# A change to a kernel

A Trainium2 kernel in raw Bass. Each change is traced through the code before it is run; then its result is given, and at the end why.

## The inputs

From the reference program:

~~~python
D_MODEL = 2048
BATCH = 1
SEQ = 256
DEPTH = 1
D_MIX = D_MODEL
D_CONV = D_MIX // 2
CONV_HEADS = 16
D_POOL = D_MIX - D_CONV
POOL_WINDOWS = (2, 4, 8, 16)
N_POOL_GROUPS = len(POOL_WINDOWS)
POOL_GROUP_DIM = D_POOL // N_POOL_GROUPS
CONV_WIDTH = 3
D_IN_PROJ = 3 * D_CONV + D_POOL
D_FF = 4 * D_MODEL
EPS = 1e-6
kernel_name = "hybrid_shortconv_pool_sqrelu_trunk"
_drawn_inputs = setup_inputs
def setup_inputs(seed: int = 0) -> dict:
    key = jax.random.key(seed)
    ks = jax.random.split(key, 12)
    f32 = jnp.float32
    x = jax.random.normal(ks[0], (BATCH, SEQ, D_MODEL), f32)
    w_in = jax.random.normal(ks[1], (DEPTH, D_MODEL, D_IN_PROJ), f32) * D_MODEL ** -0.5
    conv_w = jax.random.normal(ks[2], (DEPTH, CONV_WIDTH, D_CONV), f32) * CONV_WIDTH ** -0.5
    pool_w = jax.random.normal(ks[3], (DEPTH, N_POOL_GROUPS, POOL_GROUP_DIM, POOL_GROUP_DIM), f32) * POOL_GROUP_DIM ** -0.5
    pool_scale = 1.0 + 0.1 * jax.random.normal(ks[4], (DEPTH, D_POOL), f32)
    w_out = jax.random.normal(ks[5], (DEPTH, D_MIX, D_MODEL), f32) * D_MIX ** -0.5
    norm_mix = 1.0 + 0.05 * jax.random.normal(ks[6], (DEPTH, D_MODEL), f32)
    norm_mlp = 1.0 + 0.05 * jax.random.normal(ks[7], (DEPTH, D_MODEL), f32)
    w_up = jax.random.normal(ks[8], (DEPTH, D_MODEL, D_FF), f32) * D_MODEL ** -0.5
    w_down = jax.random.normal(ks[9], (DEPTH, D_FF, D_MODEL), f32) * D_FF ** -0.5
    norm_final = 1.0 + 0.05 * jax.random.normal(ks[10], (D_MODEL,), f32)
    return {"x": x, "w_in": w_in, "conv_w": conv_w, "pool_w": pool_w, "pool_scale": pool_scale,
            "w_out": w_out, "norm_mix": norm_mix, "norm_mlp": norm_mlp, "w_up": w_up,
            "w_down": w_down, "norm_final": norm_final}
def setup_inputs(seed=0):
    import zlib
    import numpy as np
    out = dict(_drawn_inputs(seed))
    spreads = {}
    factors = {}
    for name, (base, spread) in spreads.items():
        noise = np.random.default_rng([zlib.crc32(name.encode()), seed]).standard_normal(out[name].shape)
        drawn = base * np.exp(spread * noise) if base else spread * noise
        out[name] = __import__('jax').numpy.asarray(drawn.astype(out[name].dtype))
    for name, factor in factors.items():
        out[name] = (out[name] * factor).astype(out[name].dtype)
    return out
~~~

## The kernel

This version passes the check below. Parts that the changes do not touch are left out, as marked.

~~~python
import concourse.bass as bass
from concourse import mybir
from contextlib import ExitStack
import numpy as np
D = 2048
S = 256
P = 128
D_CONV = D_POOL = D // 2
WINDOWS = (2, 4, 8, 16)
GROUP = D_POOL // len(WINDOWS)
D_FF = 4 * D
EPS = 1e-6
KT = D // P
NT = 4
BLOCK_COLS = NT * P
CHUNKS = 4
CK = KT // CHUNKS
CHUNK_W = CK * BLOCK_COLS
IN_BLOCKS = (3 * D_CONV + D_POOL) // BLOCK_COLS
OUT_BLOCKS = D // BLOCK_COLS
FIRST_OUT = IN_BLOCKS
W_UP = FIRST_OUT + OUT_BLOCKS
UPS = D_FF // BLOCK_COLS
LEAD = 2
SEVENS = UPS - 1
SLICES = UPS // 2
OUT_UNITS = 2
OUT_ITEMS = 22
FIRST_UP = FIRST_OUT + 6
SKIPPED = CHUNKS * FIRST_UP - CHUNKS * FIRST_OUT - OUT_ITEMS
FIRST_ITEM = CHUNKS * FIRST_UP
PLAINS = 4
PLAIN_OF = ((0, 0), (1, 0), (0, 1), (1, 1))
PLAIN_RAW = (0, 1, 0, 0)
PLAIN_BANK = (0, 2)
def item_order():
    order = [("up", t, c) for t in range(LEAD) for c in range(CHUNKS)]
    for t in range(LEAD, UPS):
        d = t - LEAD
        order.append(("up", t, 0))
        if d == 0:
            order.append(("s7_t3", 0))
        order += [("a11_b11", d), ("up", t, 1), ("n6_t2", d), ("a12_b21", d), ("up", t, 2)]
        if d + 1 < SEVENS:
            order.append(("s7_t3", d + 1))
        order += [("s5_t1", d), ("up", t, 3), ("a22_t4", d), ("n3_b22", d)]
    d = SEVENS - 1
    return order + [("plain", 0), ("a11_b11", d), ("plain", 1), ("n6_t2", d), ("plain", 2),
                    ("s5_t1", d), ("a12_b21", d), ("n3_b22", d), ("plain", 3), ("a22_t4", d)]
ITEM = {name: FIRST_ITEM + i for i, name in enumerate(item_order())}
def out_order():
    return [(name, o) for o in range(OUT_UNITS)
            for name in ("s7_t3", "a11_b11", "a_n0", "n6_t2", "a12_b21", "a_n1", "s5_t1", "a22_t4",
                         "b_n0", "n3_b22", "b_n1")]
OUT = {name: CHUNKS * FIRST_OUT + i for i, name in enumerate(out_order())}
S7, A11, N6, S5, A12, N3, A22, A21 = range(8)
QUADS = 7
POOL_JOBS = 2
HALVES = S // P
IN_CROSSES = IN_BLOCKS + POOL_JOBS
POOL_AFTER = 6
PAD = max(WINDOWS) // 2
# ... lines 63 to 73 left out
def build(nc, x_t, x_rows, w_stream, w_quads, pool_w, params, g_final, out):
# ... lines 75 to 77 left out
    with ctx:
        def sb(name, shape, dt=F32):
            return ctx.enter_context(nc.sbuf_tensor(name, shape, dt))
        def sem(name):
            return ctx.enter_context(nc.semaphore(name))
        w_raw = sb("w_raw", [P, CHUNKS, CHUNK_W])
        w_hi = sb("w_hi", [P, CHUNKS, CHUNK_W], F32R)
        w_lo = sb("w_lo", [P, CHUNKS, CHUNK_W], F32R)
        x = sb("x", [P, HALVES, D])
        act_a = sb("act_a", [P, KT, 2 * S], F32R)
        act_b = sb("act_b", [P, KT, 2 * S], F32R)
        mix_mem = sb("mix_mem", [P, (KT // 2) * (PAD + S) + (KT // 2) * (2 + S)])
        win = sb("win", [P, 2, 2, PAD + S])
        cross = sb("cross", [P, NT, S])
        val = sb("val", [P, NT, S])
        first = sb("first", [P, S + PARAMS])
        inv_rms, prm = first[:, 0:S], first[:, S:S + PARAMS]
        ones = sb("ones", [P, P])
# ... lines 96 to 101 stand in the diff
        conv = v
        u = mix_mem[:, u_at:].rearrange("p (k s) -> p k s", k=KT // 2)
        pool_raw = mix_mem[:, u_at:u_at + CHUNK_W]
        x_feat = mix_mem[:, 0:KT * S].rearrange("p (k s) -> p k s", k=KT)
        g_row = mix_mem[:, D:2 * D]
        sums = (mix_mem[:, 0:CHUNK_W], mix_mem[:, CHUNK_W:2 * CHUNK_W])
        quads = act_b[:, :, :].rearrange("p (g a) s -> p g (a s)", g=8)\
                              .rearrange("p g (k s) -> p g k s", k=CK)
        sums_out = (mix_mem[:, u_at:u_at + CHUNK_W], mix_mem[:, 0:CHUNK_W])
# ... lines 111 to 114 left out
        def junk(t):
            return cross[:, 2 * t:2 * t + 2, :]
        def junk_wide(t):
            return act_b[:, 4 * t:4 * t + 4, :]
        diag = inv_rms[:, :].rearrange("p (t s) -> p t s", t=HALVES)
        tok_mean, tok_root, tok_inv, tok_tmp, tok_sum = (tok[:, i, :] for i in range(5))
# ... lines 121 to 131 left out
        chunk_used = sem("chunk_used")
# ... lines 133 to 139 left out
        x_rows_loaded = [sem(f"x_rows_loaded{t}") for t in range(HALVES)]
        ssq_ready = sem("ssq_ready")
        ssq_summed = sem("ssq_summed")
        mean_ready = sem("mean_ready")
        root_ready = sem("root_ready")
        newton = sem("newton")
        r_ready = sem("r_ready")
# ... lines 147 to 161 left out
        t1_added = sem("t1_added")
        t2_added = sem("t2_added")
        t3_added = [sem(f"t3_added{e}") for e in range(2)]
        t4_added = sem("t4_added")
        squared = sem("squared")
        part_ready = sem("part_ready")
        quad_hi_ready = sem("quad_hi_ready")
        quad_ready = sem("quad_ready")
        folded = sem("folded")
# ... lines 171 to 176 stand in the diff
        gated = sem("gated")
        taps = sem("taps")
        window_step = sem("window_step")
        diff_ready = sem("diff_ready")
        diff_hi = sem("diff_hi")
        diff_act = sem("diff_act")
        pool_hi_ready = sem("pool_hi_ready")
        pool_w_ready = sem("pool_w_ready")
        pool_done = sem("pool_done")
# ... lines 186 to 191 left out
        def bank_halves(parity, half):
            return ps[:, NT * parity:NT * parity + NT, half * S:(half + 1) * S]
        def turned_tile(j, i):
            at = S * (i % 2)
            return ps[:, row_bank(j) + i // 2, at:at + S]
        def row_bank(j):
            return NT + 2 * (j % 2)
        def quad_hi_of(g):
            return quads[:, g, :, 0:P]
        def quad_lo_of(g):
            return quads[:, g, :, P:2 * P]
        def quad_count(s, g):
            if s == SLICES - 1:
                return QUADS * s + {S7: 1, A11: 2, A21: 3, A12: 4, A22: 5, N6: 6, S5: 7, N3: 8}[g]
            return QUADS * s + g + 1
        def fold_count(d, term):
            if term == "s7_t3":
                return 1 if d == 0 else fold_count(d - 1, "a12_b21") + 1
            if d + 1 < SEVENS:
                nth = {"a11_b11": 1, "n6_t2": 2, "a12_b21": 3, "s5_t1": 5, "n3_b22": 6, "a22_t4": 7}
            else:
                nth = {"a11_b11": 1, "n6_t2": 2, "s5_t1": 3, "a12_b21": 4, "n3_b22": 5, "a22_t4": 6}
            return 1 + 7 * d + nth[term]
        def up_values(t):
            return val if t % 2 else held
        def x_quad(d, t, n):
            at = BLOCK_COLS * (2 * (d % 2) + n)
            return x[:, t, at:at + BLOCK_COLS]
        def out_folds(o, term):
            return 7 * o + ("s7_t3", "a11_b11", "n6_t2", "a12_b21", "s5_t1", "a22_t4",
                            "n3_b22").index(term) + 1
        def x_done(j):
            return out_folds(j // 2, "n3_b22" if j % 2 else "a22_t4")
# ... lines 225 to 235 left out
        def x_cols(j):
            return x[:, :, BLOCK_COLS * j:BLOCK_COLS * (j + 1)]
# ... lines 238 to 247 left out
        def piece(k):
            return slice(BLOCK_COLS * (k % CK), BLOCK_COLS * (k % CK + 1))
# ... lines 250 to 253 left out
        def _(sp):
# ... lines 255 to 268 left out
            for t in range(HALVES):
# ... lines 270 to 275 left out
            def load_out(to, o, n, c, loaded):
                sp.dma_start(to, w_stream[CHUNKS * (FIRST_OUT + 2 * o + n) + c, :, :]).then_inc(loaded, 16)
            def load_out_raw(slot, o, n, c, before):
                sp.wait_ge(lo_ready, before + 1)
# ... lines 280 to 299 left out
            def load_lead(t, c, before):
                sp.wait_ge(lo_ready, before + 1)
# ... lines 302 to 309 left out
            def load_up(t, c, before):
                sp.wait_ge(lo_ready, before + 1)
                sp.dma_start(w_raw[:, c % 2, :], w_stream[CHUNKS * (W_UP + t) + c, :, :])\
                  .then_inc(raw_loaded[c % 2], 16)
            def load_quad(to, d, n, before, loaded):
                sp.wait_ge(lo_ready, before + 1)
                sp.dma_start(to, w_quads[4 * d + n, :, :]).then_inc(loaded, 16)
            def load_sum_base(d):
                before = ITEM["up", 1, 0] if d < 2 else ITEM["a22_t4", d - 2]
                load_quad(sums[d % 2], d, 1, before, sum_base_loaded[d % 2])
# ... lines 320 to 335 left out
            def load_plain(f, before):
                slot, _ = plain_raw(f)
                k, n = PLAIN_OF[f]
                load_quad(w_raw[:, slot, :], SEVENS, 2 * k + n, before, raw_loaded[slot])
# ... lines 340 to 344 left out
            load_plain(2, ITEM["plain", 0])
# ... lines 346 to 364 left out
            sp.wait_ge(out_stored, 16 * HALVES * OUT_BLOCKS)
        @block.gpsimd
        def _(pool):
# ... lines 368 to 373 left out
            def add_out(to, o, n, c, added):
                pool.dma_start(to, w_stream[CHUNKS * (FIRST_OUT + 2 * o + n) + c, :, :],
                               accum_op=ALU.add).then_inc(added, 16)
# ... lines 377 to 390 left out
            def add_quad(to, d, n, added):
                pool.dma_start(to, w_quads[4 * d + n, :, :], accum_op=ALU.add).then_inc(added, 16)
# ... lines 393 to 408 left out
            pool.wait_ge(lo_ready, ITEM["a22_t4", SEVENS - 2] + 1)
            pool.dma_start(g_row, g_final[0:1, :].to_broadcast([P, D])).then_inc(g_loaded, 16)
        @block.tensor
        def _(pe):
# ... lines 413 to 416 left out
            def hi_of_chunk(src, c, t):
                for k in range(CK):
                    for nt in range(NT):
                        at = BLOCK_COLS * k + P * nt
                        by_hi(NT * (t % 2) + nt, w_hi[:, c, at:at + P], src[:, CK * c + k, :],
                              c == 0 and k == 0)
            def lo_of_chunk(src, c, t):
                for k in range(CK):
                    for nt in range(NT):
                        at = BLOCK_COLS * k + P * nt
                        mm = by_lo(NT * (t % 2) + nt, w_lo[:, c, at:at + P], src[:, CK * c + k, :],
                                   c == CHUNKS - 1 and k == CK - 1)
                return mm
            def pair(bank, weights_hi, weights_lo, act, first, last):
                if last:
                    pe.matmul(ps[:, bank, 0:S], weights_lo, act[:, 0:S], start=False, stop=False)
                mm = pe.matmul(ps[:, bank, :], weights_hi, act, start=first, stop=last)
                if not last:
                    mm = pe.matmul(ps[:, bank, 0:S], weights_lo, act[:, 0:S], start=False, stop=False)
                return mm
            def gemm_block(n, src, half, acts_before=None, norm=None, norm_after=0,
# ... lines 438 to 440 left out
                for c in range(CHUNKS):
# ... lines 442 to 449 left out
                    lo_of_chunk(src, c, half).then_inc(chunk_used, 1)
                    if turn_after is not None and c == 0:
                        turn_x(turn_after)
            def spread_norm(r):
                pe.wait_ge(diag_ready, HALVES * (r + 1))
                for t in range(HALVES):
                    mm = pe.matmul(ps[:, 0, P * t:P * (t + 1)], ones[:, :], diag[:, t, :],
                                   start=True, stop=True)
                mm.then_inc(spread, 1)
            def turn_x(j):
# ... lines 460 to 463 left out
                for i in range(NT):
                    for t in range(HALVES):
                        at = BLOCK_COLS * j + P * i
                        mm = pe.transpose(turned_tile(j, i)[:, P * t:P * (t + 1)],
                                          x[:, t, at:at + P], prm[:, IDENT:IDENT + P])
                mm.then_inc(turned, 1)
            def pool_job(j):
                pe.wait_ge(diff_act, 2 * j + 2)
                pe.wait_ge(summed, POOL_AFTER + j - 1)
                for g in (2 * j, 2 * j + 1):
                    for dt in range(2):
                        bank = NT * (j % 2) + 2 * (g % 2) + dt
                        for kc in range(2):
                            at = S * kc + P * dt
                            mm = pair(bank, pool_hi[:, g, at:at + P], pool_lo[:, g, at:at + P],
                                      act_b[:, 2 * g + kc, :], kc == 0, kc == 1)
                mm.then_inc(pool_done, 1)
# ... lines 481 to 483 left out
            for k in range(KT):
# ... lines 485 to 490 left out
                for nt in range(NT):
                    at = BLOCK_COLS * (k % CK) + P * nt
                    by_hi(nt, w_hi[:, c, at:at + P], act_a[:, k, :], k == 0)
# ... lines 494 to 497 left out
                for nt in range(NT):
                    at = BLOCK_COLS * (k % CK) + P * nt
                    mm = by_lo(nt, w_lo[:, c, at:at + P], act_a[:, k, :], k == KT - 1)
                if is_last(k):
                    mm.then_inc(chunk_used, 1)
# ... lines 503 to 513 left out
            def weights_of(of, g, k):
                return of[:, g % 4, BLOCK_COLS * k:BLOCK_COLS * (k + 1)]
            def out_term(which, o, bank, first):
                g = OUT[which, o]
                to = ps[:, bank, :]
                if which in ("a11_b11", "a12_b21", "a22_t4"):
                    tile, t = {"a11_b11": (0, 0), "a12_b21": (CK, 0), "a22_t4": (CK, 1)}[which]
# ... lines 521 to 523 left out
                else:
                    nth = ("s7_t3", "s5_t1", "n6_t2", "n3_b22").index(which)
                    of_hi = [quads[:, combos[nth], k, 0:P] for k in range(CK)]
                    of_lo = [quads[:, combos[nth], k, P:2 * P] for k in range(CK)]
                    pe.wait_ge(combo_lo, nth + 1)
                pe.wait_ge(hi_ready, g + 1)
                for k in range(CK):
                    pe.matmul(to, of_hi[k], weights_of(w_hi, g, k),
                              start=first and k == 0, stop=False, skip_group_check=not first)
                    pe.matmul(to, of_lo[k], weights_of(w_hi, g, k),
                              start=False, stop=False, skip_group_check=not first)
                pe.wait_ge(lo_ready, g + 1)
                for k in range(CK):
                    mm = pe.matmul(to, of_hi[k], weights_of(w_lo, g, k),
                                   start=False, stop=k == CK - 1, skip_group_check=not first)
                mm.then_inc(chunk_used, 1)
            def out_plain(which, o):
# ... lines 541 to 546 left out
                for k in range(CK):
                    for at in (0, S):
                        for t in range(HALVES):
                            pe.matmul(ps[:, bank + t, :], act_a[:, tile + k, at + P * t:at + P * (t + 1)],
                                      weights_of(w_hi, g, k), start=not second and k == 0 and at == 0,
                                      stop=False)
                pe.wait_ge(lo_ready, g + 1)
                for k in range(CK):
                    for t in range(HALVES):
                        mm = pe.matmul(ps[:, bank + t, :], act_a[:, tile + k, P * t:P * (t + 1)],
                                       weights_of(w_lo, g, k), start=False,
                                       stop=second and k == CK - 1)
                last = which == "b_n1" and o == OUT_UNITS - 1
                mm.then_inc(chunk_used, 1 + (SKIPPED if last else 0))
            pe.wait_ge(summed, turn(FIRST_OUT - 2) + 1)
            for o in range(OUT_UNITS):
                if o:
                    pe.wait_ge(folded_out, out_folds(o - 1, "a22_t4"))
# ... lines 565 to 583 left out
                out_term("a22_t4", o, 1, False)
# ... lines 585 to 590 left out
            def lead_block(t):
                for c in range(CHUNKS):
# ... lines 593 to 601 left out
                    lo_of_chunk(act_a, c, t).then_inc(chunk_used, 1)
# ... lines 603 to 608 left out
            def up_chunk(t, c):
# ... lines 610 to 613 left out
                for k in range(CK):
                    for nt in range(NT):
                        at = BLOCK_COLS * k + P * nt
                        by_hi(nt, w_hi[:, g % 4, at:at + P], act_a[:, CK * c + k, :],
                              c == 0 and k == 0)
                pe.wait_ge(lo_ready, g + 1)
                for k in range(CK):
                    for nt in range(NT):
                        at = BLOCK_COLS * k + P * nt
                        mm = by_lo(nt, w_lo[:, g % 4, at:at + P], act_a[:, CK * c + k, :],
                                   c == CHUNKS - 1 and k == CK - 1)
                mm.then_inc(chunk_used, 1)
            def term(which, d, quad, bank, first):
# ... lines 627 to 629 left out
                to = ps[:, bank, :]
                for k in range(CK):
                    pe.matmul(to, quads[:, quad, k, 0:P], weights_of(w_hi, g, k),
                              start=first and k == 0, stop=False, skip_group_check=not first)
                    pe.matmul(to, quads[:, quad, k, P:2 * P], weights_of(w_hi, g, k),
                              start=False, stop=False, skip_group_check=not first)
                pe.wait_ge(lo_ready, g + 1)
                for k in range(CK):
                    mm = pe.matmul(to, quads[:, quad, k, 0:P], weights_of(w_lo, g, k),
                                   start=False, stop=k == CK - 1, skip_group_check=not first)
                mm.then_inc(chunk_used, 1)
            for t in range(LEAD, UPS):
# ... lines 642 to 646 left out
                else:
                    pe.wait_ge(folded, fold_count(d - 1, "n3_b22"))
                term("a11_b11", d, A11, NT, True)
                up_chunk(t, 1)
                pe.wait_ge(folded, fold_count(d, "a11_b11"))
                term("n6_t2", d, N6, NT, False)
                term("a12_b21", d, A12, NT + 3, True)
                up_chunk(t, 2)
                if d + 1 < SEVENS:
                    term("s7_t3", d + 1, S7, bank_b(d + 1), True)
                pe.wait_ge(folded, fold_count(d, "n6_t2"))
                term("s5_t1", d, S5, NT, False)
                up_chunk(t, 3)
# ... lines 660 to 665 stand in the diff
                bank = PLAIN_BANK[n]
                of_half = ((A11, A21), (A12, A22))[k2]
                pe.wait_ge(hi_ready, g + 1)
                for k in range(CK):
                    for at in (0, P):
                        for t in halves:
                            pe.matmul(ps[:, bank + t, :], quads[:, of_half[t], k, at:at + P],
                                      weights_of(w_hi, g, k), start=k2 == 0 and k == 0 and at == 0,
                                      stop=False)
                pe.wait_ge(lo_ready, g + 1)
                for k in range(CK):
                    for t in halves:
                        mm = pe.matmul(ps[:, bank + t, :], quads[:, of_half[t], k, 0:P],
                                       weights_of(w_lo, g, k), start=False,
                                       stop=k2 == 1 and k == CK - 1)
                if done:
                    mm.then_inc(chunk_used, 1)
                return mm
            d, last_slice = SEVENS - 1, SLICES - 1
            pe.wait_ge(quad_ready, quad_count(last_slice, A21))
            pe.wait_ge(summed, turn(W_UP) + UPS)
            plain(0, range(HALVES), True)
            pe.wait_ge(folded, fold_count(d - 1, "n3_b22"))
            term("a11_b11", d, A11, NT, True)
            pe.wait_ge(quad_ready, quad_count(last_slice, A22))
            plain(1, range(HALVES), True)
            pe.wait_ge(folded, fold_count(d, "a11_b11"))
            term("n6_t2", d, N6, NT, False)
            plain(2, range(HALVES), True)
            pe.wait_ge(folded, fold_count(d, "n6_t2"))
            term("s5_t1", d, S5, NT, False)
            term("a12_b21", d, A12, NT + 3, True)
            pe.wait_ge(folded, fold_count(d, "s5_t1"))
# ... lines 699 to 705 stand in the diff
            def split(n, c):
                act.wait_ge(raw_loaded[c], 16 * n + 16)
                if not (isinstance(n, int) and n == 0):
                    act.wait_ge(chunk_used, 4 * n + (c - 3))
                act.activation(w_hi[:, c, :], w_raw[:, c, :], ACT.Copy).then_inc(hi_ready, 1)
            def take_cross(t, parity):
                if not (isinstance(t, int) and t == 0):
                    act.wait_ge(summed, t)
                act.activation(cross[:, :, :], bank_halves(parity, 1), ACT.Copy).then_inc(cross_ready, 1)
            def take_block(n, parity):
                act.wait_ge(chunk_used, 4 * n + 4)
# ... lines 717 to 722 left out
            def square_half(t, j, count):
                act.wait_ge(ssq_ready, count - HALVES)
                act.activation(junk(count % 2), x[:, t, BLOCK_COLS * j:BLOCK_COLS * (j + 1)],
                               ACT.Square, accum_out=ssq[:, t, j:j + 1]).then_inc(ssq_ready, 1)
            def square_rows(j, before):
                for t in range(HALVES):
                    square_half(t, j, before + t + 1)
            def root(r, t0, t1):
                act.wait_ge(mean_ready, r + 1)
                act.activation(tok_root[:, t0:t1], tok_mean[:, t0:t1], ACT.Sqrt)\
                   .then_inc(root_ready, 1)
            def take_spread(r):
                act.wait_ge(spread, r + 1)
                act.activation(inv_rms[:, :], ps[:, 0, 0:S], ACT.Copy).then_inc(inv_rms_ready, 1)
            act.wait_ge(consts_set, 1)
            act.activation(tok_root[:, 0:1], ones[:, 0:1], ACT.Sqrt)
            act.wait_ge(params_loaded, 16)
            for k in range(KT):
# ... lines 741 to 745 left out
                act.activation(w_hi[:, k // CK, piece(k)], w_raw[:, k // CK, piece(k)], ACT.Copy)\
# ... lines 747 to 752 left out
            for t in range(HALVES):
                act.wait_ge(x_rows_loaded[t], 16)
                act.activation(junk_wide(t), x[:, t, :], ACT.Square, accum_out=ssq[:, t, 0:1])\
                   .then_inc(ssq_ready, 1)
            root(0, 0, HALVES)
# ... lines 758 to 786 left out
            for j in range(POOL_JOBS):
# ... lines 788 to 790 left out
                for i in range(NT):
                    mm = act.activation(act_b[:, NT * j + i, 0:S], val[:, i, :], ACT.Copy,
                                        scale=col(POOL_SCALE + NT * j + i))
                mm.then_inc(act_hi_ready, 1)
                for i in range(NT):
                    mm = act.activation((held, cross)[j][:, i, :], val[:, i, :], ACT.Copy,
                                        scale=col(POOL_SCALE + NT * j + i))
                mm.then_inc(pool_scaled, 1)
                if j == 0:
                    split(6, CHUNKS - 1)
            def hi_of(g, raw, inc=1):
                act.wait_ge(chunk_used, g - 3)
                act.activation(w_hi[:, g % 4, :], raw, ACT.Copy).then_inc(hi_ready, inc)
# ... lines 804 to 806 left out
            def conv_hi(j):
                act.wait_ge(value_ready, j + 1)
                act.wait_ge(chunk_used, CHUNKS * (FIRST_OUT - 1) + 3 + j)
# ... lines 810 to 818 left out
            def square_turned(j):
                act.wait_ge(summed, turn(FIRST_OUT + j) + 1)
                act.wait_ge(folded_out, x_done(j))
                square_rows(j, HALVES * (1 + j))
# ... lines 823 to 854 left out
            hi_of(OUT["a22_t4", 0], sums_out[0])
# ... lines 856 to 873 left out
            hi_of(OUT["a22_t4", 1], sums_out[1])
# ... lines 875 to 885 left out
            root(1, 0, HALVES)
# ... lines 887 to 890 left out
            def take_up(t):
                act.wait_ge(chunk_used, ITEM["up", t, CHUNKS - 1] + 1)
# ... lines 893 to 897 left out
            def square_up(t):
                act.wait_ge(value_ready, 2 + t + 1)
                to = up_values(t)
                act.activation(to[:, :, :], to[:, :, :], ACT.Square).then_inc(squared, 1)
            def quad_hi(s, g, src, used_by=None):
                if s and used_by:
                    act.wait_ge(chunk_used, ITEM[used_by, 2 * s - 1] + 1)
# ... lines 905 to 915 left out
            for t in range(LEAD, UPS):
# ... lines 917 to 941 left out
                if folding:
                    act.wait_ge(part_ready, parts + 3)
                    quad_hi(s, N3, part_1, "n3_b22")
                    quad_hi(s, A22, val[:, :, P:S], "a22_t4")
# ... lines 946 to 957 left out
                hi_of(ITEM["a22_t4", d], sums[d % 2])
                act.wait_ge(raw_loaded[3], 16 * (W_UP + LEAD + 2 * d + 2))
                hi_of(ITEM["n3_b22", d], w_raw[:, 3, :])
            def plain_hi(f):
                slot, loads = plain_raw(f)
                act.wait_ge(raw_loaded[slot], 16 * (loads + 1))
                hi_of(ITEM["plain", f], w_raw[:, slot, :])
# ... lines 965 to 973 left out
            quad_hi(last_slice, A22, val[:, :, P:S], "a22_t4")
# ... lines 975 to 990 left out
            before = HALVES * (1 + OUT_BLOCKS)
            act.wait_ge(rows_added, 1)
            square_half(0, 2, before + 1)
            square_half(1, 2, before + 2)
            act.wait_ge(t4_added, 16 * (d + 1))
            hi_of(ITEM["a22_t4", d], sums[d % 2])
            act.wait_ge(folded, fold_count(d, "s5_t1"))
            square_half(1, 1, before + 3)
            act.wait_ge(folded, fold_count(d, "a12_b21"))
            square_half(0, 0, before + 4)
            act.wait_ge(folded, fold_count(d, "n3_b22"))
            square_half(0, 1, before + 5)
            act.wait_ge(half_updated, 1)
            square_half(0, 3, before + 6)
            root(2, 0, 1)
            def scale_rows(t):
                act.wait_ge(r_ready, 2 + t + 1)
                act.wait_ge(x_times_g, 2 + t)
                for j in range(2):
                    xj = x[:, t, BLOCK_COLS * j:BLOCK_COLS * (j + 1)]
                    act.activation(xj, xj, ACT.Copy, scale=r_tok[:, t:t + 1]).then_inc(out_by_act, 1)
# ... lines 1012 to 1019 stand in the diff
            act.dma_start(out[:, 1, BLOCK_COLS:2 * BLOCK_COLS], x[:, 1, BLOCK_COLS:2 * BLOCK_COLS])\
               .then_inc(out_stored, 16)
        @block.vector
        def _(dve):
            def split(n, c):
                dve.wait_ge(hi_ready, 4 * n + (c + 1))
                dve.tensor_tensor(out=w_lo[:, c, :], in0=w_raw[:, c, :],
                                  in1=w_hi[:, c, :].bitcast(F32), op=ALU.subtract)\
                   .then_inc(lo_ready, 1)
            def add_halves(t, parity, crosses):
                dve.wait_ge(cross_ready, crosses)
                dve.tensor_tensor(out=val[:, :, :], in0=bank_halves(parity, 0),
                                  in1=cross[:, :, :], op=ALU.add).then_inc(summed, 1)
# ... lines 1033 to 1041 left out
            def times_inv_rms(count, to):
                dve.tensor_tensor(out=to, in0=val[:, :, :], in1=by_token(), op=ALU.mult)\
# ... lines 1044 to 1053 left out
            def lo_of_scaled(to, src, c):
                return dve.scalar_tensor_tensor(out=to[:, S:2 * S], in0=src, scalar=col(c),
                                                in1=to[:, 0:S].bitcast(F32),
                                                op0=ALU.mult, op1=ALU.subtract)
            def sum_squares(r, t0, t1, first, count):
                dve.wait_ge(ssq_ready, count)
                dve.tensor_reduce(out=tok_sum[:, t0:t1], in_=ssq[:, t0:t1, 0:OUT_BLOCKS],
                                  axis=mybir.AxisListType.X, op=ALU.add).then_inc(ssq_summed, 1)
                dve.wait_ge(ssq_summed, first)
            def token_mean(t0, t1, sums):
                dve.tensor_scalar(tok_mean[:, t0:t1], sums, 1.0 / D, EPS, op0=ALU.mult, op1=ALU.add)\
                   .then_inc(mean_ready, 1)
            def token_rms(r, t0, t1):
                mean, inv, tmp = tok_mean[:, t0:t1], tok_inv[:, t0:t1], tok_tmp[:, t0:t1]
                def step(i, op):
                    op.then_inc(newton, 1)
                    dve.wait_ge(newton, 4 * r + i + 1)
                dve.wait_ge(root_ready, r + 1)
                step(0, dve.reciprocal(inv, tok_root[:, t0:t1]))
                step(1, dve.tensor_tensor(out=tmp, in0=mean, in1=inv, op=ALU.mult))
                step(2, dve.tensor_tensor(out=tmp, in0=tmp, in1=inv, op=ALU.mult))
                step(3, dve.tensor_scalar(tmp, tmp, -0.5, 1.5, op0=ALU.mult, op1=ALU.add))
                dve.tensor_tensor(out=r_tok[:, t0:t1], in0=inv, in1=tmp, op=ALU.mult)\
                   .then_inc(r_ready, 1)
                dve.wait_ge(r_ready, r + 1)
            def spread_rms(r):
                token_mean(0, HALVES, ssq[:, :, 0] if r == 0 else tok_sum)
                token_rms(r, 0, HALVES)
                for t in range(HALVES):
                    dve.tensor_scalar(diag[:, t, :], prm[:, IDENT:IDENT + P], r_tok[:, t:t + 1], None,
                                      op0=ALU.mult).then_inc(diag_ready, 1)
            for k in range(KT):
# ... lines 1086 to 1091 left out
                dve.tensor_tensor(out=w_lo[:, k // CK, piece(k)], in0=w_raw[:, k // CK, piece(k)],
                                  in1=w_hi[:, k // CK, piece(k)].bitcast(F32), op=ALU.subtract)\
# ... lines 1094 to 1097 left out
            dve.wait_ge(ssq_ready, HALVES)
# ... lines 1099 to 1106 left out
            def diff(g):
                vg = v[:, 2 * g:2 * g + 2, :]
                src, to = vg, 0
                n_steps = g + 1
                to = (g + 1 + n_steps - 1) % 2
                for i in range(n_steps):
                    shift = 1 << i
                    dst = win[:, to, :, :]
                    window(dve.tensor_tensor(out=dst[:, :, PAD:PAD + S], in0=src[:, :, PAD:PAD + S],
                                             in1=src[:, :, PAD - shift:PAD + S - shift], op=ALU.add))
                    src, to = dst, 1 - to
# ... lines 1118 to 1120 left out
                window(dve.tensor_tensor(out=d[:, :, PAD:PAD + EDGE], in0=src[:, :, PAD:PAD + EDGE],
                                         in1=edge_inv, op=ALU.mult))
                window(dve.tensor_tensor(out=d[:, :, PAD:PAD + EDGE], in0=d[:, :, PAD:PAD + EDGE],
                                         in1=vg[:, :, PAD:PAD + EDGE], op=ALU.subtract))
                dve.scalar_tensor_tensor(out=d[:, :, PAD + EDGE:PAD + S],
                                         in0=src[:, :, PAD + EDGE:PAD + S],
                                         scalar=1.0 / WINDOWS[g], in1=vg[:, :, PAD + EDGE:PAD + S],
                                         op0=ALU.mult, op1=ALU.subtract).then_inc(diff_ready, 1)
# ... lines 1129 to 1159 left out
            def c_block(j):
                def go():
# ... lines 1162 to 1165 left out
                    dve.tensor_tensor(out=uj, in0=uj, in1=by_token(), op=ALU.mult)\
                       .then_inc(normed, 1)
                return go
            def take_xt(j):
                uj = u[:, NT * j:NT * j + NT, 2:2 + S]
                dve.tensor_tensor(out=uj, in0=uj, in1=val[:, :, :], op=ALU.mult).then_inc(gated, 1)
                dve.wait_ge(gated, j + 1)
            def convolve(j):
                for tap in range(3):
                    for i in range(NT * j, NT * j + NT):
                        w = col(CONV_W + (KT // 2) * tap + i)
                        to = conv[:, i, PAD:PAD + S]
                        if tap == 0:
                            op = dve.tensor_scalar(to, u[:, i, 0:S], w, None, op0=ALU.mult)
                        else:
                            op = dve.scalar_tensor_tensor(out=to, in0=u[:, i, tap:tap + S],
                                                          scalar=w, in1=to,
                                                          op0=ALU.mult, op1=ALU.add)
# ... lines 1184 to 1258 left out
            def out_fold(which, o):
# ... lines 1260 to 1263 left out
                dve.wait_ge(chunk_used, OUT[which, o] + 1)
# ... lines 1265 to 1267 left out
                to = x_quad(o, t, n)
                dve.tensor_tensor(out=to, in0=to, in1=ps[:, bank, :], op=op).then_inc(folded_out, 1)
            def add_rows(j):
                dve.wait_ge(chunk_used, OUT["b_n1" if j % 2 else "b_n0", j // 2] + 1)
                dve.wait_ge(folded_out, x_done(j))
                dve.tensor_tensor(out=x_cols(j), in0=ps[:, row_bank(j):row_bank(j) + HALVES, :],
                                  in1=x_cols(j), op=ALU.add).then_inc(summed, 1)
# ... lines 1275 to 1321 left out
            out_sum_lo("a22_t4", 1)
# ... lines 1323 to 1325 left out
            out_fold("a22_t4", 1)
# ... lines 1327 to 1336 left out
            sum_squares(1, 0, HALVES, 1, HALVES * (1 + OUT_BLOCKS))
# ... lines 1338 to 1340 left out
            def add_up(t):
                to = up_values(t)
                dve.wait_ge(cross_ready, IN_CROSSES + t + 1)
                dve.tensor_tensor(out=to[:, :, :], in0=bank_halves(1 if t == 1 else 0, 0),
                                  in1=cross[:, :, :], op=ALU.add).then_inc(summed, 1)
                dve.wait_ge(summed, turn(W_UP) + t + 1)
                dve.wait_ge(inv_rms_ready, 2)
                dve.scalar_tensor_tensor(out=to[:, :, :], in0=to[:, :, :], scalar=0.0, in1=by_token(),
                                         op0=ALU.max, op1=ALU.mult).then_inc(value_ready, 1)
# ... lines 1350 to 1354 left out
            def fold(term, d, bank, t, n, op):
                dve.wait_ge(chunk_used, ITEM[term, d] + 1)
                count = fold_count(d, term)
                if count > 1:
                    dve.wait_ge(folded, count - 1)
                to = x_quad(d, t, n)
                dve.tensor_tensor(out=to, in0=to, in1=ps[:, bank, :], op=op).then_inc(folded, 1)
# ... lines 1362 to 1376 left out
            for t in range(LEAD, UPS):
# ... lines 1378 to 1387 left out
                if folding:
                    made(dve.tensor_tensor(out=part_0, in0=val[:, :, P:S], in1=held[:, :, P:S],
                                           op=ALU.subtract))
                    made(dve.scalar_tensor_tensor(out=part_1, in0=held[:, :, 0:P], scalar=-1.0,
                                                  in1=part_0, op0=ALU.mult, op1=ALU.subtract))
# ... lines 1393 to 1397 left out
                if d:
                    fold("a22_t4", d - 1, bank_b(d - 1), 1, 0, ALU.add)
                else:
                    fold("s7_t3", 0, bank_b(0), 1, 1, ALU.subtract)
                if folding:
                    quad_lo(s, N6, part_1)
                    quad_lo(s, S5, part_0)
                    made(dve.scalar_tensor_tensor(out=part_1, in0=part_1, scalar=-1.0,
                                                  in1=val[:, :, 0:P], op0=ALU.mult, op1=ALU.subtract))
# ... lines 1407 to 1410 left out
                fold("a11_b11", d, NT, 0, 0, ALU.add)
# ... lines 1412 to 1414 left out
                if folding:
                    quad_lo(s, N3, part_1)
                    quad_lo(s, A22, val[:, :, P:S])
# ... lines 1418 to 1422 left out
                fold("n6_t2", d, NT, 1, 0, ALU.add)
                lo_of(ITEM["s5_t1", d], w_raw[:, 2, :])
                fold("a12_b21", d, NT + 3, 0, 0, ALU.add)
                up_lo(t, 3)
                lo_of(ITEM["a22_t4", d], sums[d % 2])
# ... lines 1428 to 1430 left out
            def plain_lo(f):
                lo_of(ITEM["plain", f], w_raw[:, plain_raw(f)[0], :])
            def add_rows_of(j, f, bank):
                dve.wait_ge(chunk_used, ITEM["plain", f] + 1)
                dve.tensor_tensor(out=x_cols(j), in0=ps[:, bank:bank + HALVES, :], in1=x_cols(j),
                                  op=ALU.add).then_inc(rows_added, 1)
# ... lines 1437 to 1445 left out
            quad_lo(last_slice, A22, val[:, :, P:S])
# ... lines 1447 to 1449 left out
            made(dve.scalar_tensor_tensor(out=part_1, in0=held[:, :, 0:P], scalar=-1.0,
                                          in1=part_0, op0=ALU.mult, op1=ALU.subtract))
            fold("a22_t4", d - 1, bank_b(d - 1), 1, 0, ALU.add)
            quad_lo(last_slice, N6, part_1)
            fold("a11_b11", d, NT, 0, 0, ALU.add)
# ... lines 1455 to 1457 left out
            made(dve.scalar_tensor_tensor(out=part_1, in0=part_1, scalar=-1.0,
                                          in1=val[:, :, 0:P], op0=ALU.mult, op1=ALU.subtract))
            quad_lo(last_slice, N3, part_1)
            fold("n6_t2", d, NT, 1, 0, ALU.add)
            lo_of(ITEM["s5_t1", d], w_raw[:, 2, :])
            add_rows_of(2, 1, PLAIN_BANK[0])
# ... lines 1464 to 1467 left out
            fold("a12_b21", d, NT + 3, 0, 0, ALU.add)
            fold("n3_b22", d, NT, 0, 1, ALU.subtract)
            lo_of(ITEM["a22_t4", d], sums[d % 2])
            before = HALVES * (1 + OUT_BLOCKS)
            def times_g(j, t0, t1, squares):
                dve.wait_ge(ssq_ready, before + squares)
                xj = x[:, t0:t1, BLOCK_COLS * j:BLOCK_COLS * (j + 1)]
                gj = g_row[:, None, BLOCK_COLS * j:BLOCK_COLS * (j + 1)]\
                    .to_broadcast([P, t1 - t0, BLOCK_COLS])
                dve.tensor_tensor(out=xj, in0=xj, in1=gj, op=ALU.mult).then_inc(x_times_g, 1)
            def update(t):
# ... lines 1479 to 1487 stand in the diff
                                         scalar=r_tok[:, t:t + 1], in1=g_row[:, cols],
# ... lines 1489 to 1507 stand in the diff
    w = w.reshape(CHUNKS, CK, P, -1, BLOCK_COLS)[:, :, :, order]
    return w.transpose(3, 0, 2, 1, 4).reshape(len(order) * CHUNKS, P, CHUNK_W)
def kernel(x, w_in, conv_w, pool_w, pool_scale, w_out, norm_mix, norm_mlp, w_up, w_down, norm_final):
    import concourse.bacc as bacc
    from concourse.bass_utils import run_bass_kernel_spmd
    x, w_in, conv_w, pool_w, pool_scale, w_out, norm_mix, norm_mlp, w_up, w_down, norm_final = (
        np.asarray(a) for a in (x, w_in, conv_w, pool_w, pool_scale, w_out, norm_mix, norm_mlp,
                                w_up, w_down, norm_final))
    def tiles(a):
# ... lines 1517 to 1520 left out
    quads = w_down[0].reshape(SLICES, 2, CK, P, 2, 2, BLOCK_COLS).transpose(0, 4, 1, 5, 3, 2, 6)
    edge_inv = np.array([[1.0 / min(t + 1, w) for t in range(EDGE)] for w in WINDOWS], np.float32)
    arrays = {
        "x_t": np.ascontiguousarray(x[0].T.reshape(KT, P, S).transpose(1, 0, 2)),
        "x_rows": np.ascontiguousarray(x[0].reshape(HALVES, P, D).transpose(1, 0, 2)),
        "w_stream": np.concatenate(stream),
        "w_quads": np.ascontiguousarray(quads.reshape(4 * UPS, P, CHUNK_W)),
        "pool_w": np.ascontiguousarray(
            pool_w[0].reshape(len(WINDOWS), 2, P, GROUP).transpose(2, 0, 1, 3).reshape(P, CHUNK_W)),
        "params": np.ascontiguousarray(np.concatenate(
            [x[0].T[0:P], tiles(norm_mix[0]), tiles(norm_mlp[0]),
             tiles(conv_w[0][0]), tiles(conv_w[0][1]), tiles(conv_w[0][2]), tiles(pool_scale[0]),
             np.broadcast_to(edge_inv.reshape(1, -1), (P, edge_inv.size)),
             np.eye(P, dtype=np.float32)], axis=1)),
        "g_final": np.ascontiguousarray(norm_final.reshape(1, D)),
# ... lines 1536 to 1539 left out
    out = nc.dram_tensor("out", (P, HALVES, D), F32, kind="ExternalOutput").ap()
# ... lines 1541 to 1543 left out
    return np.ascontiguousarray(got.transpose(1, 0, 2)).reshape(1, S, D)
~~~

## The check

Each version is built for the chip and then run in the instruction-level simulator with its race detector on. The run must end, and the outputs must be finite and agree with the reference within bounds. A version can fail by a data race, a semaphore race, a deadlock, NaN or inf, wrong values, a read of memory that it has not written, or a refusal by the build. The simulator fills memory that was never written with NaN and refuses most reads of bytes that still belong to an earlier tile.

## Change 1, to the kernel above

~~~diff
--- before.py
+++ after.py
@@ -96,6 +96,7 @@
         tok = sb("tok", [P, 5, HALVES])
         r_tok = sb("r_tok", [P, HALVES])
         ssq = sb("ssq", [P, HALVES, OUT_BLOCKS])
+        ssq_last = sb("ssq_last", [P, HALVES])
         ps = ctx.enter_context(nc.psum_tensor("ps", [P, 2 * NT, 2 * S], F32))
         u_at = (KT // 2) * (PAD + S)
         v = mix_mem[:, 0:u_at].rearrange("p (k s) -> p k s", k=KT // 2)
@@ -171,6 +172,7 @@
         rows_added = sem("rows_added")
         half_done = sem("half_done")
         half_updated = sem("half_updated")
+        tail_ready = sem("tail_ready")
         g_loaded = sem("g_loaded")
         x_times_g = sem("x_times_g")
         normed = sem("normed")
@@ -660,6 +662,19 @@
                 term("a22_t4", d, A22, bank_b(d), False)
                 pe.wait_ge(folded, fold_count(d, "s5_t1"))
                 term("n3_b22", d, N3, NT, False)
+            def last_cols(at):
+                g = ITEM["plain", 3]
+                to = ps[:, PLAIN_BANK[1] + 1, at:at + S]
+                for k in range(CK):
+                    w = w_hi[:, g % 4, BLOCK_COLS * k + at:BLOCK_COLS * k + at + S]
+                    for part in (0, P):
+                        pe.matmul(to, quads[:, A22, k, part:part + P], w, start=False, stop=False,
+                                  skip_group_check=at > 0)
+                for k in range(CK):
+                    w = w_lo[:, g % 4, BLOCK_COLS * k + at:BLOCK_COLS * k + at + S]
+                    mm = pe.matmul(to, quads[:, A22, k, 0:P], w, start=False, stop=k == CK - 1,
+                                   skip_group_check=at > 0)
+                mm.then_inc(half_done, 1)
             def plain(f, halves, done):
                 g = ITEM["plain", f]
                 k2, n = PLAIN_OF[f]
@@ -699,7 +714,8 @@
             term("n3_b22", d, N3, NT, False)
             plain(3, (0,), True)
             term("a22_t4", d, A22, bank_b(d), False)
-            plain(3, (1,), False).then_inc(half_done, 1)
+            last_cols(0)
+            last_cols(S)
         @block.scalar
         def _(act):
             act.dma_start(first[:, :], params[:, :]).then_inc(params_loaded, 16)
@@ -1012,8 +1028,11 @@
             scale_rows(0)
             act.wait_ge(folded, fold_count(d, "a22_t4"))
             square_half(1, 0, before + 7)
-            act.wait_ge(half_updated, 2)
-            square_half(1, 3, before + 8)
+            for e in range(2):
+                act.wait_ge(half_updated, 2 + e)
+                act.wait_ge(ssq_ready, before + 6 + e)
+                act.activation(junk(e)[:, 0, :], x[:, 1, 3 * BLOCK_COLS + S * e:3 * BLOCK_COLS + S * (e + 1)],
+                               ACT.Square, accum_out=ssq_last[:, e:e + 1]).then_inc(ssq_ready, 1)
             root(3, 1, 2)
             scale_rows(1)
             act.wait_ge(out_by_act, 4)
@@ -1479,9 +1498,37 @@
                 xt = x[:, t, 3 * BLOCK_COLS:D]
                 dve.tensor_tensor(out=xt, in0=ps[:, PLAIN_BANK[1] + t, :], in1=xt, op=ALU.add)\
                    .then_inc(half_updated, 1)
-            def half_mean(t, squares):
-                sum_squares(2 + t, t, t + 1, 2 + t, before + squares)
-                token_mean(t, t + 1, tok_sum[:, t:t + 1])
+            def update_last(e):
+                xt = x[:, 1, 3 * BLOCK_COLS + S * e:3 * BLOCK_COLS + S * (e + 1)]
+                dve.wait_ge(half_done, 1 + e)
+                dve.tensor_tensor(out=xt, in0=ps[:, PLAIN_BANK[1] + 1, S * e:S * (e + 1)], in1=xt,
+                                  op=ALU.add).then_inc(half_updated, 1)
+            tails = [0]
+            def tail_step(op):
+                op.then_inc(tail_ready, 1)
+                tails[0] += 1
+                dve.wait_ge(tail_ready, tails[0])
+            def sum_most(t, squares):
+                dve.wait_ge(ssq_ready, before + squares)
+                tail_step(dve.tensor_reduce(out=tok_sum[:, t:t + 1], in_=ssq[:, t:t + 1, 0:OUT_BLOCKS - 1],
+                                            axis=mybir.AxisListType.X, op=ALU.add))
+                tail_step(dve.tensor_scalar(tok_sum[:, t:t + 1], tok_sum[:, t:t + 1], 1.0 / D, EPS,
+                                            op0=ALU.mult, op1=ALU.add))
+            def add_mean(t, to, part, squares):
+                dve.wait_ge(ssq_ready, before + squares)
+                return dve.scalar_tensor_tensor(out=to, in0=part, scalar=1.0 / D, in1=tok_sum[:, t:t + 1],
+                                                op0=ALU.mult, op1=ALU.add)
+            def half_rms(t):
+                mean, inv, tmp = tok_mean[:, t:t + 1], tok_inv[:, t:t + 1], tok_tmp[:, t:t + 1]
+                half = tok_sum[:, t:t + 1]
+                tail_step(dve.tensor_scalar(half, mean, -0.5, None, op0=ALU.mult))
+                dve.wait_ge(root_ready, 2 + t + 1)
+                tail_step(dve.reciprocal(inv, tok_root[:, t:t + 1]))
+                tail_step(dve.scalar_tensor_tensor(out=tmp, in0=inv, scalar=half, in1=inv,
+                                                   op0=ALU.mult, op1=ALU.mult))
+                dve.scalar_tensor_tensor(out=r_tok[:, t:t + 1], in0=tmp, scalar=1.5, in1=inv,
+                                         op0=ALU.add, op1=ALU.mult).then_inc(r_ready, 1)
+                dve.wait_ge(r_ready, 2 + t + 1)
             def scale(t, j):
                 cols = slice(BLOCK_COLS * j, BLOCK_COLS * (j + 1))
                 dve.scalar_tensor_tensor(out=x[:, t, cols], in0=x[:, t, cols],
@@ -1489,19 +1536,24 @@
                                          op0=ALU.mult, op1=ALU.mult).then_inc(out_by_dve, 1)
             dve.wait_ge(chunk_used, ITEM["plain", 3] + 1)
             update(0)
+            sum_most(0, 5)
             dve.wait_ge(g_loaded, 16)
             times_g(1, 0, HALVES, 5)
-            half_mean(0, 6)
+            add_mean(0, tok_mean[:, 0:1], ssq[:, 0, 3:4], 6).then_inc(mean_ready, 1)
+            dve.wait_ge(mean_ready, 3)
             times_g(0, 0, 1, 4)
-            token_rms(2, 0, 1)
+            half_rms(0)
             fold("a22_t4", d, bank_b(d), 1, 0, ALU.add)
             scale(0, 3)
-            dve.wait_ge(half_done, 1)
-            update(1)
+            update_last(0)
+            sum_most(1, 7)
+            update_last(1)
             times_g(0, 1, HALVES, 7)
-            half_mean(1, 8)
+            tail_step(add_mean(1, tok_sum[:, 1:2], ssq_last[:, 0:1], 8))
+            add_mean(1, tok_mean[:, 1:2], ssq_last[:, 1:2], 9).then_inc(mean_ready, 1)
+            dve.wait_ge(mean_ready, 4)
             scale(0, 2)
-            token_rms(3, 1, 2)
+            half_rms(1)
             scale(1, 3)
             scale(1, 2)
 def blocks_of(w, order):
~~~

### Trace

1. The diff by hunk.
 - SBUF gains `ssq_last` [P, 2].
 - Semaphore `tail_ready` is added.
 - PE gains `last_cols(at)`: bank `PLAIN_BANK[1] + 1` = 3, columns `at:at + S`, +1 on `half_done`.
 - The PE tail replaces `plain(3, (1,), False)` by `last_cols(0)` and `last_cols(S)`.
 - ACT splits the square of x[:, 1, 1536:2048] into two 256-column pieces, waiting on `half_updated` 2 and 3.
 - DVE replaces `half_mean` by `update_last`, `sum_most`, `add_mean` and `half_rms`.
 - The DVE tail is reordered around these; the calls of `token_rms` for r = 2, 3 go.

2. Space. 3 × 32768 (w) + 16384 (x) + 2 × 32768 (act) = 180224. `mix_mem` has 8·264 + 8·258 = 4176 floats, 16704 bytes: 196928. `win` 4224, `cross` and `val` 4096 each: 209344. `first`: PARAMS = 64 + 128 + 4·EDGE, and with EDGE at most 16 the tensor is 2048 bytes; `ones` 512: 211904. `tok` 40, `r_tok` 8, `ssq` 32, `ssq_last` 8: 211992. Against about 208 KiB roughly 800 bytes remain, so it fits. EDGE's definition is left out, but 16 is an upper guess from `max(WINDOWS)`.

3. Does `last_cols` compute the removed half? For f = 3, `PLAIN_OF[3]` = (1, 1): k2 = 1, n = 1, and `of_half[1]` is A22, bank 2 + 1 = 3. The hi weights meet A22's hi and lo, the lo weights meet A22's hi, for k = 0..3. Columns 512k + at to + 256 cover both halves. Same products, same bank.

4. Is the accumulation state right? `plain(2, ...)` has k2 = 0 and starts bank 3 over 512 columns with `start=True` at its first matmul; every `last_cols` matmul has `start=False`, so it adds where bits are set. `last_cols(0)` stops the group; the later call carries `skip_group_check=at > 0`. No new clear of the bank's bits occurs, so neither half is lost.

5. Weights. `plain(3, (0,), True)` waits `hi_ready` and `lo_ready` for g before the new matmuls on the same queue. Its `chunk_used` increment lets the slot go early, but only `("a22_t4", d)` follows ITEM `("plain", 3)`, in the next slot, so no later item rewrites slot g % 4.

6. ACT counts. `before` = 2·5 = 10. Squares 1..7 bring `ssq_ready` to 17. For e = 0 the wait is 16, and the earlier user of `junk(0)` was count 16: done. For e = 1 the wait is 17, the earlier user of `junk(1)`: done. `half_updated` goes 1 (`update(0)`), 2, 3; the waits are 1, 2, 3. Final `ssq_ready` is 19.

7. DVE sums. `sum_most(0, 5)` waits 15; counts 1, 4, 5 are (0,2), (0,0), (0,1), so `ssq[:, 0, 0:3]` is complete. `add_mean(0, ...)` waits 16, block 3. `sum_most(1, 7)` waits 17; counts 2, 3, 7 fill `ssq[:, 1, 0:3]`. Then 18 for `ssq_last[:, 0:1]` and 19 for `ssq_last[:, 1:2]`. Every byte is written before its read.

8. Arithmetic. The partial is sum/D + EPS, plus part/D each time. `half` = −0.5·mean, tmp = inv·half·inv, r = (tmp + 1.5)·inv, the same Newton step as before. Same-engine reads after writes are closed by `tail_step` waits, `mean_ready` 3 and 4, and `r_ready` 3 and 4. `mean_ready` stood at 2 after r = 0 and 1, so `root(2, ...)` and `root(3, ...)` wait for matching values.

9. Could the tail deadlock? DVE's `add_mean(0)` needs ACT's sixth square, which needs `half_updated` 1, made earlier. `half_rms(0)` needs `root(2)`, released by `mean_ready` 3. ACT's count 7 needs the a22_t4 fold, after `half_rms(0)`. `update_last(0)` precedes `sum_most(1, 7)`, and both ACT pieces follow. PE's tail has no printed wait on any of this after the term. No cycle.

10. x hazards. `scale(1, 3)` rewrites x[:, 1, 1536:2048] after `ssq_ready` 19, when ACT has read both pieces. `times_g(0, 1, HALVES, 7)` follows the square of (1, 0). `scale_rows(1)` waits `x_times_g` 3, which arrives. Ordered.

11. Is bank 3 private while DVE reads it? `mm.then_inc(half_done, 1)` in `last_cols(0)` fires when columns 0:256 are finished. PE then issues `last_cols(S)` with no wait: 4·2 + 4 = 12 matmuls writing bank 3, columns 256:512, on all 128 partitions. DVE passes `dve.wait_ge(half_done, 1 + e)` with e = 0, value 1, and reads `ps[:, PLAIN_BANK[1] + 1, 0:S]`, also bank 3 on all partitions.

12. Could something close it? The only edge is PE to DVE, for the first half. `last_cols(S)` does not wait on `half_updated`, and `update_last(0)` does not wait for `half_done` 2. DVE may arrive late, if `half_rms(0)`, the fold and `scale(0, 3)` outlast PE, but nothing enforces that. Disjoint columns do not help: the Trainium skill's PSUM page says two engines on one bank and 32-partition quadrant collide even at disjoint columns, raising `PSUM_COLLISION`, and that guarding must go by bank × quadrant.

13. Contrast with the removed form. Previously `half_done` came after the whole of bank 3 was finished, and `update(0)` read bank 2 while PE was on bank 3 or on `bank_b(d)`. The change is what brings read and write into one bank. `update_last(1)` waits 2, after all PE work, and is safe.

14. Weighing: counts, values, space and waits hold. The one fault is the unordered DVE read of bank 3, columns 0:256, against PE writes into bank 3, columns 256:512. Bytes are disjoint, so a byte-only detector would accept it; a check by bank reports a conflict. The forecast is a PSUM bank conflict at `update_last(0)` against `last_cols(S)`.

Verdict before the run: it fails with a data race (chance of passing: 33 in 100).

### Result

The version failed with a data race.

~~~text
PsumBankConflict: PSUM bank conflict (core 0): DVE READ(ps) and the earlier PE WRITE(ps) both use PSUM bank 3, partitions 0-31, and nothing orders them: the earlier instruction is PE instruction #4880 and engine DVE is only synchronized with PE instructions through #4868.
Prior Instruction I-5992 :  PE Matmult out=[dt.float32@ps_set+1792:[[4096, 128], [1, 256]]] in=[dt.float32r@w_lo_set+7936:[[8192, 128], [1, 256]], dt.float32r@act_b_set+6912:[[8192, 128], [1, 128]]] start_tensor_calc=False stop_tensor_calc=True tile_size=(128, 128) tile_position=(0, 0)  update:S[half_done]++1
Current Instruction I-8618 : DVE TensorTensor wait:S[half_done]>=1 out=[dt.float32@x_set+3584:[[4096, 128], [1, 256]]] in=[dt.float32@ps_set+1536:[[4096, 128], [1, 256]], dt.float32@x_set+3584:[[4096, 128], [1, 256]]] op=AluOpType.add  update:S[half_updated]++1
~~~

## Trying a fix

Steps 11 and 12 found it: DVE #I-8618, `update_last(0)`, reads bank 3 at ps+1536 after `half_done` 1, while PE I-5992, the end of `last_cols(S)`, writes ps+1792 there. The overlap needs two banks: `bank_b(SEVENS - 2)` is free once its last fold is done.

~~~diff
--- before.py
+++ after.py
@@ -665,5 +665,5 @@
             def last_cols(at):
                 g = ITEM["plain", 3]
-                to = ps[:, PLAIN_BANK[1] + 1, at:at + S]
+                to = ps[:, bank_b(SEVENS - 2) if at else PLAIN_BANK[1] + 1, at:at + S]
                 for k in range(CK):
                     w = w_hi[:, g % 4, BLOCK_COLS * k + at:BLOCK_COLS * k + at + S]
@@ -676,4 +676,8 @@
                                    skip_group_check=at > 0)
                 mm.then_inc(half_done, 1)
+            def cuts(bank, t):
+                if bank == PLAIN_BANK[1] and t == 1:
+                    return ((bank + t, 0, S), (bank_b(SEVENS - 2), S, 2 * S))
+                return ((bank + t, 0, 2 * S),)
             def plain(f, halves, done):
                 g = ITEM["plain", f]
@@ -685,13 +689,15 @@
                     for at in (0, P):
                         for t in halves:
-                            pe.matmul(ps[:, bank + t, :], quads[:, of_half[t], k, at:at + P],
-                                      weights_of(w_hi, g, k), start=k2 == 0 and k == 0 and at == 0,
-                                      stop=False)
+                            for b, c0, c1 in cuts(bank, t):
+                                pe.matmul(ps[:, b, c0:c1], quads[:, of_half[t], k, at:at + P],
+                                          weights_of(w_hi, g, k)[:, c0:c1],
+                                          start=k2 == 0 and k == 0 and at == 0, stop=False)
                 pe.wait_ge(lo_ready, g + 1)
                 for k in range(CK):
                     for t in halves:
-                        mm = pe.matmul(ps[:, bank + t, :], quads[:, of_half[t], k, 0:P],
-                                       weights_of(w_lo, g, k), start=False,
-                                       stop=k2 == 1 and k == CK - 1)
+                        for b, c0, c1 in cuts(bank, t):
+                            mm = pe.matmul(ps[:, b, c0:c1], quads[:, of_half[t], k, 0:P],
+                                           weights_of(w_lo, g, k)[:, c0:c1], start=False,
+                                           stop=k2 == 1 and k == CK - 1)
                 if done:
                     mm.then_inc(chunk_used, 1)
@@ -1502,5 +1508,6 @@
                 xt = x[:, 1, 3 * BLOCK_COLS + S * e:3 * BLOCK_COLS + S * (e + 1)]
                 dve.wait_ge(half_done, 1 + e)
-                dve.tensor_tensor(out=xt, in0=ps[:, PLAIN_BANK[1] + 1, S * e:S * (e + 1)], in1=xt,
+                bank = bank_b(SEVENS - 2) if e else PLAIN_BANK[1] + 1
+                dve.tensor_tensor(out=xt, in0=ps[:, bank, S * e:S * (e + 1)], in1=xt,
                                   op=ALU.add).then_inc(half_updated, 1)
             tails = [0]
~~~

`update_last(0)` reads bank 3 while `last_cols(S)` writes another bank. That bank's final reader, the fold of `a22_t4` at d - 1, has count 7d + 1, and PE waits for 7d + 2 before `plain(2, ...)`. Both halves start and stop in their own bank. No semaphore count or SBUF byte changes. The definition of `bank_b` is left out, so its being distinct from banks 0 to 4 and 7 is likely, not shown; a hidden tail fault is the other risk. Chance of passing: 86 in 100.

The patched version stopped with an error in the simulator.

~~~text
RuntimeError: Attempt to read from psum tensor ps but that data is in the middle of an accumulation group. 
~~~

### A second try, on top of the first

The first fault is no longer the one reported; the patch fell short in the group flags. The message names only `ps`, so the instruction is deduced. `plain(2, ...)` now opens a second group, in columns 256:512 of `bank_b(SEVENS - 2)`, with the group check on. Its closing matmul, k = 3 in `last_cols(S)`, carries `skip_group_check=at > 0`, which is likely to keep its `stop` out of the group record. `update_last(1)` then reads a group still recorded as open. In change 1 both halves shared bank 3, so `last_cols(0)` had likely closed that bank's group and the second call needed the flag. One repair is to close the second group under the check, so both skips in `last_cols` go. No other printed call closes a freshly opened group with the skip.

~~~diff
--- before.py
+++ after.py
@@ -669,10 +669,8 @@
                     w = w_hi[:, g % 4, BLOCK_COLS * k + at:BLOCK_COLS * k + at + S]
                     for part in (0, P):
-                        pe.matmul(to, quads[:, A22, k, part:part + P], w, start=False, stop=False,
-                                  skip_group_check=at > 0)
+                        pe.matmul(to, quads[:, A22, k, part:part + P], w, start=False, stop=False)
                 for k in range(CK):
                     w = w_lo[:, g % 4, BLOCK_COLS * k + at:BLOCK_COLS * k + at + S]
-                    mm = pe.matmul(to, quads[:, A22, k, 0:P], w, start=False, stop=k == CK - 1,
-                                   skip_group_check=at > 0)
+                    mm = pe.matmul(to, quads[:, A22, k, 0:P], w, start=False, stop=k == CK - 1)
                 mm.then_inc(half_done, 1)
             def cuts(bank, t):
~~~

Each half now has one checked group over the same 256 columns of its own bank: started by the first k = 0 matmul of `plain(2, ...)`, continued, and stopped by its `last_cols` call before `half_done` rises. `update_last` then reads closed groups. The check becomes stricter, not looser. The risk is that the unnamed read was another one, or that the end of the kernel hides a further race; the products, counts and space are unchanged. Chance of passing: 86 in 100.

The patched version passed the check.

The run confirms that separate banks and checked groups pass; it was not made on a chip. The patch cures the fault and adds no wait: PE's second half may still overlap DVE's first read. The separate banks are what cure the conflict. The second edit leaves every product, output address and wait as it was and changes only what the simulator's group check records; on trn2 the flag that ends a group has no observable effect. The first try gives up only compactness: `plain(2, ...)` issues 12 more matmuls. The first try's "start and stop in their own bank" was not borne out as checked while the skip stayed. What `bank_b` returns was inferred, its definition being left out.

## Why change 1 failed

The rule is by bank and quadrant, not by address, from the Trainium skill's page on PSUM. Before the change, `half_done` rose once, after the last matmul into bank 3, so no PE write to that bank could meet DVE's read.

The runs add a second rule, of the simulator's group record: a group opened under the check has to be closed under it before its bytes are read. A `stop=True` that carries `skip_group_check=True` did not count there; with the skips removed and nothing else altered, the version passed.

A chip would be harmed if the accesses overlapped: the Trainium skill reports `PSUM_COLLISION` and wrong read data for TensorE writes against VectorE reads, even at disjoint columns. Whether DVE arrives early enough was not run.

The trace in hindsight. The forecast was right. Steps 11 and 12 decided it and hold: the 12 matmuls counted there are the distance from #4868 to #4880. Step 2 rests on a guess for EDGE, left out; the run reached simulation, so the build did not refuse for space. Steps 6 to 10, on counts and the tail's order, were not settled by the first failing run, which stopped earlier; the patched version keeps those counts and that order, and the check accepts them there.

To carry over. When an evacuation is split so that one engine reads the first half while PE still writes the second, check that the halves lie in different PSUM banks or 32-partition quadrants, or that the read is ordered against every PE write to the same bank and quadrant; disjoint columns are not enough. When a half moves to a bank of its own, check that a group opened under the simulator's group check is also closed under it before it is read.
